# A change to a kernel

A Trainium2 kernel in raw Bass. Each change is traced through the code before it is run; then its result is given, and at the end why.

## The inputs

From the reference program:

~~~python
D_MODEL = 1024
BATCH = 1
SEQ = 256
DEPTH = 2
D_MIX = D_MODEL
W_GROUP = D_MIX // 4
HEAD_DIM = 64
ROT_DIM = HEAD_DIM // 4
ROPE_THETA = 500000.0
Q_BLOCK = 128
EPS = 1e-6
DSA_HEADS = W_GROUP // HEAD_DIM
IDX_HEADS = 8
IDX_DIM = 32
IDX_ROT = IDX_DIM // 4
DSA_TOPK = 256
NSA_HEADS = W_GROUP // HEAD_DIM
CMP_LEN = 32
CMP_STRIDE = 16
SLC_BLOCK = 64
SLC_TOPN = 16
WINDOW = 512
CONV_WIDTH = 3
POOL_GROUPS = 4
POOL_WINDOWS = (2, 4, 8, 16)
POOL_CH = W_GROUP // POOL_GROUPS
D_IN = sum(w for _, w in IN_SPLITS)
take_rows = jax.vmap(lambda a, i: a[i])
GRID_W = 64
CTX_LEN = 256
D_FF = 2816
GLA_HEADS = 4
GLA_DK = 64
GLA_DV = 128
GLA_QK = GLA_HEADS * GLA_DK
GLA_V = GLA_HEADS * GLA_DV
GLA_RANK = 16
GLA_TAU = 16.0
GLA_CHUNK = 64
MLA_HEADS = 4
MLA_D_NOPE = 128
MLA_D_ROPE = 64
MLA_D_V = 128
MLA_D_CQ = 384
MLA_D_CKV = 128
MLA_SCALE = (MLA_D_NOPE + MLA_D_ROPE) ** -0.5
NA_HEADS = 16
NA_HEAD_DIM = 64
NA_KH = 8
NA_KW = 16
ROPE_BASE = 10000.0
N_EVEN = (DEPTH + 1) // 2
def setup_inputs(seed=0):
    out = dict(first_inputs(seed))
    for name, value in second_inputs(seed + 1).items():
        if name != "x":
            out[name + "_2"] = value
    return out
def setup_inputs(seed=0):
    import zlib
    import numpy as np
    out = dict(_drawn_inputs(seed))
    spreads = {}
    factors = {'pe_cmp': 8.0,
     'gla_wg2_b_2': 2.948,
     'gla_norm_g_2': 8.0,
     'mla_q_norm_g_2': 8.0,
     'mla_kv_norm_g_2': 8.0,
     'na_rpb_2': 5.028}
    for name, (base, spread) in spreads.items():
        noise = np.random.default_rng([zlib.crc32(name.encode()), seed]).standard_normal(out[name].shape)
        drawn = base * np.exp(spread * noise) if base else spread * noise
        out[name] = __import__('jax').numpy.asarray(drawn.astype(out[name].dtype))
    for name, factor in factors.items():
        out[name] = (out[name] * factor).astype(out[name].dtype)
    return out
~~~

## The kernel

This version passes the check below. Parts that the changes do not touch are left out, as marked.

~~~python
from contextlib import ExitStack
import numpy as np
import concourse.bass as bass
from concourse import mybir
F32 = mybir.dt.float32
F32R = mybir.dt.float32r
ALU = mybir.AluOpType
ACT = mybir.ActivationFunctionType
AX = mybir.AxisListType.X
P = 128
D = 1024
KT = D // P
T = 256
DEPTH = 2
# ... lines 15 to 18 left out
ALPHA = (2 * DEPTH) ** 0.25
# ... lines 20 to 32 left out
GROUP = 12
ADA_N = 6
def layer_plan():
# ... lines 36 to 40 left out
    after, j = {}, 0
    for u in range(-1, 6):
        after[u] = []
        for _ in range(ADA_AT.get(u, 0)):
# ... lines 45 to 53 left out
def stage_table():
    runs = []
    for l in range(DEPTH):
        runs.append((f"layer{l}", len(PLAN), SLAB))
    for l in range(DEPTH):
# ... lines 59 to 67 left out
START, SIZE, KIND = {}, [], []
for _name, _n, _f in RUNS:
    START[_name] = len(SIZE)
    SIZE += [{"vb": KT * 148}.get(_name, _f)] * _n
    KIND += [kind for kind, _ in PLAN] if _name.startswith("layer") else ["dense"] * _n
for _l in range(DEPTH):
# ... lines 74 to 82 left out
FIRSTS = [START[n] for n in ("ffi100", "even", "ffi200", "ffi110", "odd", "ffi210")]
# ... lines 84 to 112 left out
CONST, CONST_N = columns([("ident", P), ("ones", P), ("permA", P), ("permI", P), ("permM", P), ("pairsum", GROUP)])
C1, C1_N = columns([("ropeA", 2 * T), ("ropeI", 2 * T), ("ropeC", 32), ("tri", T), ("cmpm", 32), ("invc", 2 * T)])
C2, C2_N = columns([("ropeM", 2 * T), ("gmask", 2 * P), ("reset", 2 * T)])
VEC, VEC_N = columns([("norm", DEPTH * KT), ("fnorm", KT), ("conv", DEPTH * 6), ("pscale", DEPTH * 2), ("pe", DEPTH * 32),
                      ("adab", DEPTH * 72), ("c", 2 * KT), ("bg", 4), ("gnorm", 1), ("qnorm", 3), ("kvnorm", 1)])
SML, SML_N = columns([("poolw", DEPTH * 2 * P), ("wg2", 2 * P)])
class Idx:
    def __init__(self, base, reg=None):
        self.base, self.reg = base, reg
    def __add__(self, n):
        return Idx(self.base + n, self.reg)
    @property
    def slot(self):
        return BANKED[self.base] % RING
    @property
    def turn(self):
        return BANKED[self.base] // RING
    @property
    def lent(self):
        return self.base - BANKED[self.base]
    @property
    def d(self):
        return BANKED[self.base]
    @property
    def par(self):
        return self.d % 2
    def count(self, per_group, at_zero):
        return at_zero if self.reg is None else self.reg * per_group + at_zero
def build(nc, a):
    ctx = ExitStack()
    sems = {}
    def sig(name):
        if name not in sems:
            sems[name] = ctx.enter_context(nc.semaphore(name))
        return sems[name]
    with ctx:
        base = [(nc.sbuf_base + 63) // 64 * 64]
        limit = nc.sbuf_usable_end
        def fixed(name, shape, dt=F32):
            n = int(np.prod(shape[1:])) * 4
            t = nc.alloc_sbuf_tensor_at(name, shape, dt, offset=base[0])
            base[0] += (n + 31) // 32 * 32
            return t
        raw_at = base[0]
        raw = fixed("raw", [P, RING, SLAB])
        rest = nc.alloc_sbuf_tensor_at("rest", [P, RING, SLAB], F32R, offset=raw_at)
        wh = fixed("wh", [P, RING, SLAB], F32R)
        x_at = base[0]
        X = fixed("X", [P, KT, 2 * T])
        xh = fixed("xh", [P, KT, 2 * T], F32R)
        xl = fixed("xl", [P, KT, 2 * T], F32R)
        lent = [nc.alloc_sbuf_tensor_at(f"lent{n}", [P, KT, 2 * T], F32, offset=x_at + n * KT * 2 * T * 4)[:, :, T:2 * T]
                for n in range(LENT_RING)]
        AM = [nc.alloc_sbuf_tensor_at(f"AM{d}", [P, 4, 2 * T], F32, offset=x_at + (1 + d) * KT * 2 * T * 4) for d in range(2)]
        const = fixed("const", [P, CONST_N])
        vec = fixed("vec", [P, VEC_N])
        sml = fixed("sml", [P, SML_N])
        mod = fixed("mod", [P, DEPTH, 9, KT, 2])
        tiny = fixed("tiny", [P, 144])
        tiny2 = fixed("tiny2", [P, T])
        one = fixed("one", [P, 1])
        arena0 = base[0]
        ends = {}
        def phase(spec):
            out, o = {}, arena0
            for name, shape, *dt in spec:
                n = (int(np.prod(shape[1:])) * 4 + 31) // 32 * 32
                out[name] = nc.alloc_sbuf_tensor_at(name, shape, dt[0] if dt else F32, offset=o)
                o += n
                ends[name] = o
            assert o <= limit, (spec[0][0], o - limit)
            return out
        def cst(name, tab=None, at=None):
            at, tab = at or CONST, tab or const
            o, n = at[name]
            return tab[:, o:o + n]
        def vcol(name, i, n=1):
            o, _ = VEC[name]
            return vec[:, o + i:o + i + n]
        ident, ones = cst("ident"), cst("ones")
        PS = ctx.enter_context(nc.psum_tensor("PS", [P, 8, 512], F32))
        slab_full = [sig(f"slab_full{s}") for s in range(RING)]
        lent_full = [sig(f"lent_full{s}") for s in range(LENT_RING)]
        hi_done, slab_used = sig("hi_done"), sig("slab_used")
        lo_done = {"dve": sig("lo_done_dve")}
        drained = [sig("drained_even"), sig("drained_odd")]
        chunk_full = [sig(f"chunk_full{s}") for s in range(CHUNK_RING)]
        chunk_used, cond_in, cond_ready = sig("chunk_used"), sig("cond_in"), sig("cond_ready")
        vec_in, const_in, acts_in, acts2_in = sig("vec_in"), sig("const_in"), sig("acts_in"), sig("acts2_in")
        out_stored = sig("out_stored")
        dve_step, act_step = sig("dve_step"), sig("act_step")
        b1 = phase([("CZ", [P, KT, 64]), ("TR", [P, 512]), ("c1", [P, C1_N]), ("MIX", [P, 8, T]), ("SM", [P, 4, 2, T]),
                    ("QK", [P, 7, T]), ("QI", [P, 3, T]), ("PT", [P, 2, 2, 512]), ("AB", [P, P + T]), ("CC", [P, 2, T]), ("CX", [P, 2, T]), ("CB", [P, 2, T]),
                    ("DU", [P, 2, 16 + T]), ("SG", [P, 8, T]), ("VT", [P, 2, T]), ("VW", [P, 2, 148]),
                    ("KC", [P, 2, 16]), ("VC", [16, P]), ("UP", [P, 2, 2 + T]), ("W2", [P, 2, 16 + T])])
        ff = phase([("HH", [P, FH, 2 * T], F32R), ("HL", [P, FH, 2 * T], F32R), ("SQ", [P, KT, 2 * T]),
                    ("HF", [P, 2, 2 * T]), ("SI", [P, 2, 2 * T]), ("NRM", [P, 4, 2 * T]), ("CBR", [P, 2, D])])
        assert ends["W2"] <= ends["NRM"]
        ev = phase([("c2", [P, C2_N]), ("Q", [P, 2, 2 * T]), ("K", [P, 2, 2 * T]), ("LK", [P, 2, 2 * T]),
                    ("V", [P, 4, 512]), ("CQ", [P, 4, 2 * T]), ("RS", [P, 4, 2 * T]),
                    ("W", [P, 12, 2 * T]), ("KDT", [P, 2, 4, P]), ("S", [P, 8, 2, P]),
                    ("OA", [P, 4, 2 * T])])
        ml = phase([("c2_", [P, C2_N]), ("PR", [P, 4, 512]), ("LK_", [P, 2, 2 * T]),
                    ("PTM", [P, 4, 512]), ("CQ_", [P, 4, 2 * T]),
                    ("RS_", [P, 4, 2 * T]), ("SQ_", [P, 4, 2 * T]), ("QN", [P, 4, 2 * T]),
                    ("QR", [P, 2, 2 * T]), ("KN", [P, 4, 2 * T]), ("VM", [P, 4, 512])])
        od = phase([("nmask", [P, 64]), ("RPB", [P, 16, 7, 64]), ("NQ", [P, 8, T]), ("NK", [P, 8, 2 * T]),
                    ("NV", [P, 4, 1024]), ("NP", [P, 4, 512]), ("NPT", [P, 4, 512])])
        def turns_of(name):
            n = next(r[1] for r in RUNS if r[0] == name)
            turns = (n - (START[name] + n == NSLABS)) // 4
            return turns if turns >= 2 else 0
        def runs_of(eng, name, step):
            s0, n = START[name], dict((r[0], r[1]) for r in RUNS)[name]
            turns = turns_of(name)
            if turns:
                with eng.Fori(0, turns) as it:
                    for u in range(4):
                        step(Idx(s0 + u, it), it * 4 + u)
            for k in range(4 * turns, n):
                step(Idx(s0 + k), k)
        def steps_of(name, step):
            for k in range(dict((r[0], r[1]) for r in RUNS)[name]):
                step(Idx(START[name] + k), k)
        def width(i, after):
            turns = 1
            if i.reg is not None:
                turns = next(turns_of(name) for name, n, _ in RUNS if START[name] <= i.base < START[name] + n)
# ... lines 241 to 260 left out
        def act_ahead(act, i):
            n = 0 if i.base - 1 in FIRSTS else 2 if i.base in FIRSTS else next_split(i)
            if n:
                split_hi(act, i + n, width(i, n))
        def dve_ahead(dve, i):
            n = 0 if i.base - 1 in FIRSTS else 2 if i.base in FIRSTS else next_split(i)
# ... lines 267 to 271 left out
        def slab_begin(pe, i):
            wait_split(pe, i)
            if i.d >= 2:
                pe.wait_ge(drained[i.par], i.count(2, i.d // 2))
# ... lines 276 to 342 left out
            dve.reciprocal(out, out).then_inc(ready, 1)
        def act_root(act, out):
            roots["act"] += 1
            act.wait_ge(on["var_ready"], roots["act"])
            act.activation(out, out, ACT.Sqrt).then_inc(on["root_done"], 1)
        def bc(ap, n):
            return ap.unsqueeze(1).broadcast_to([ap.shape[0], n, ap.shape[1]])
        def bl(ap, n):
            return ap.unsqueeze(len(ap.shape)).broadcast_to(list(ap.shape) + [n])
        UNITS = ["SW", "C", "A0", "S1", "W1", "A1"]
        UN = len(UNITS)
        CTX_PARTS = ((0, 1, 2), (3, 4, 5), (6, 7))
        CZ, TR, c1 = b1["CZ"], b1["TR"], b1["c1"]
        SMF = b1["SM"][:, :, :, :].rearrange("p a b c -> p (a b c)")
        CXF = b1["CX"][:, :, :].rearrange("p c t -> p (c t)")
        BLK = b1["PT"][:, 0, 0, :].rearrange("p (v n j) -> p v n j", v=2, n=16)
        ccol = lambda name: cst(name, c1, C1)
        PTC = [b1[n][:, 0:2, :].rearrange("p a t -> p (a t)") for n in ("QI", "CB")]
        SEGS = {"A0": 4, "SW": 8, "C": 8, "S1": 4, "W1": 4, "A1": 4}
        KEYS = {"A0": P, "SW": P, "C": NCMP, "S1": T, "W1": T, "A1": T}
        AL = nc.alloc_sbuf_tensor_at("AL", [P, 1024], F32, offset=ends["CX"] - 4 * T * 4)
        SM3 = [b1["SM"][:, 0:2, :, :].rearrange("p a b c -> p (a b c)"), b1["SM"][:, 2:4, :, :].rearrange("p a b c -> p (a b c)"), AL[:, :]]
        def score_banks(u):
            return (4, 0)[u % 2]
        def segments(u):
# ... lines 368 to 374 stand in the diff
                    ln_sum z_out z_in z_ln ge_in ge_done kq_ready kd_t kdt_done att_out att_masked u_out s_ready og_out oa_done
                    gq_sum gq_sq mg_hi mg_lo mg_ready cq_sq cq_sum cq_ready cq_hi cq_lo qk2_ready rm_out c2_in c3_in qkv_ready""".split()
        on = {n: sig(n) for n in names}
        block = ctx.enter_context(nc.Block())
        STAGE_OF = {base: m for m, steps in CHUNK_STEPS.items() for base, _ in steps}
        ADA = ff["SQ"][:, :, :].rearrange("p (s a) n -> p s (a n)", s=CHUNK_RING)
        CBR = ff["CBR"]
        @block.sync
        def _(sp):
            def load_chunks(base):
                for n in CHUNKS_OF.get(base, ()):
                    m = STAGE_OF[base]
                    if n in (0, CHUNKS_END[0], CHUNKS_END[2]):
                        sp.wait_ge(on["xm_lo"], KT * (m + 1))
                    if n >= CHUNK_RING:
                        sp.wait_ge(chunk_used, n - CHUNK_RING + 1)
                    sp.dma_start(ADA[:, n % CHUNK_RING, :], a["adat"][n]).then_inc(chunk_full[n % CHUNK_RING], 16)
            sp.dma_start(X[:, KT // 2:, 0:T], a["x"][:, KT // 2:, :]).then_inc(acts2_in, 16)
            for name, n, f in RUNS:
                def load(i, k, name=name):
                    if KIND[i.base] in WHOLE:
                        if i.lent >= LENT_RING:
                            sp.wait_ge(slab_used, LENT[i.lent - LENT_RING] + 1)
                        sp.dma_start(lent[i.lent % LENT_RING], a[name][k].rearrange("p (k n) -> p k n", k=KT))\
                            .then_inc(lent_full[i.lent % LENT_RING], 16)
# ... lines 400 to 404 left out
                    src = a[name][bass.ds(k, 1)].rearrange("a p n -> p (a n)") if i.reg is not None else a[name][k]
                    f = SIZE[i.base]
                    sp.dma_start(raw[:, i.slot, 0:f], src[:, 0:f]).then_inc(slab_full[i.slot], 16)
                if name.startswith("layer"):
                    for k in LOAD_ORDER:
                        load(Idx(START[name] + k), k)
                        if START[name] + k == 0:
                            sp.dma_start(const[:, :], a["const"]).then_inc(const_in, 16)
# ... lines 413 to 418 left out
            sp.wait_ge(on["x_chunk"], KT * 7)
# ... lines 420 to 453 left out
        def act_modulate(act, m):
            for k in range(KT):
                act.wait_ge(on["x_chunk"], KT * m + k + 1)
# ... lines 457 to 470 left out
        def dve_modulate(dve, m, norm, centre=None):
            n = WIDTH[m - 1] if m else T
            def take_rest(k):
                if k == 0:
                    dve.wait_ge(on["v_done"], m + 1)
# ... lines 476 to 478 left out
            for k in range(KT):
                norm(k).then_inc(on["x_chunk"], 1)
                if m < 6:
                    if k:
                        take_rest(k - 1)
                    if m and k == 2:
                        split_lo(dve, Idx(FIRSTS[m] + 1), SIZE[FIRSTS[m] + 1])
                if centre is not None and k + 2 < KT:
                    centre(k + 2)
                if m < 6 and k == 0:
                    dve.wait_ge(on["x_chunk"], KT * m + 1)
                    for cols, scale, shift in modulations(m):
                        mm = dve.tensor_scalar(SQ[:, k, cols], X[:, k, cols], scale(k), shift(k), ALU.mult, ALU.add)
                    mm.then_inc(on["v_done"], 1)
            if m < 6:
                take_rest(KT - 1)
        def last_pair(eng, i):
            for par in range(2):
                last = i.d - (i.d - par) % 2
                eng.wait_ge(drained[par], last // 2 + 1)
        def add_residual(dve, m, l, j, i, k, bank, inc):
# ... lines 500 to 505 left out
                mm = dve.scalar_tensor_tensor(out=xk, in0=PS[:, bank, br * T:(br + 1) * T], scalar=g, in1=xk,
                                              op0=ALU.mult, op1=ALU.add)
            if inc:
                mm.then_inc(drained[i.par], 1)
            return mm
        def act_squares(act, m, i, chunks):
            n = WIDTH[m]
            if m in CHUNKS_END:
                act.wait_ge(chunk_used, CHUNKS_END[m])
            late = [slice(k, k + 1) for k in range(chunks.start, chunks.stop)] if chunks.stop == KT else [chunks]
            for part in late:
                if part.stop < chunks.stop:
                    act.wait_ge(on["x6_ready"], 1 if m == 1 else 2)
                else:
                    act.wait_ge(drained[i.par], i.d // 2 + 1)
                act.activation(SQ[:, part, 0:n], X[:, part, 0:n], ACT.Square).then_inc(on["ln_sq"], 1)
        def pool_stats(pool, ch, m, slabs):
            n = WIDTH[m]
            for s, (i, chunks) in enumerate(slabs[:-1]):
                for j, (src, sem, count) in enumerate(((X, drained[i.par], i.d // 2 + 1), (SQ, on["ln_sq"], SQUARES[m] + s + 1))):
                    pool.wait_ge(sem, count)
                    for k in range(chunks.start, chunks.stop):
                        if k == 0:
                            continue
                        ins = pool.tensor_tensor(NRM[:, j, 0:n], src[:, 0, 0:n] if k == 1 else NRM[:, j, 0:n], src[:, k, 0:n], ALU.add)
                        if k < EARLY[m] - 1:
# ... lines 532 to 539 stand in the diff
                    mm = pe.matmul(PS[:, 5 + 2 * j, t:t + 1], NRM[:, j, t * P:(t + 1) * P], ones[:, 0:1], start=True, stop=True)
                mm.then_inc(on["ln_sum"], 1)
            for bank, at in ((4, 120), (6, 128)):
                pe.wait_ge(on["row_ready"], 2 * m + (1 if bank == 4 else 2))
                for t in range(n // P):
# ... lines 545 to 550 stand in the diff
                dve.wait_ge(drained[i.par], i.d // 2 + 1)
            else:
                dve.wait_ge(on["x6_ready"], 1 if m == 1 else 2)
            for j in range(2):
                if j:
                    dve.wait_ge(on["ln_sq"], SQUARES[m + 1] - 7 + k)
                if k == 7 and m in (1, 4):
                    dve.wait_ge(on["ln_sixth"], 2 * (1 if m == 1 else 2) - 1 + j)
                mm = dve.tensor_tensor(NRM[:, j, 0:n], NRM[:, j, 0:n], (X, SQ)[j][:, k, 0:n], ALU.add)
                mm.then_inc(on["ln_all" if k == 7 else "ln_sixth"], 1)
        def post_norm(dve, ch, m):
            n, nt = WIDTH[m], WIDTH[m] // P
            mu, mu2, var = (tiny[:, o:o + nt] for o in (120, 124, 128))
            def centre(k):
                dve.tensor_tensor(X[:, k, 0:n], X[:, k, 0:n], PS[:, 4, 0:n], ALU.subtract).then_inc(on["x_centred"], 1)
            dve.wait_ge(on["ln_in"], 2 * m + 2)
            i, chunks = last_slabs(m)[-1]
            for k in range(chunks.stop - 1, chunks.stop):
                sum_late(dve, m, k)
            dve.wait_ge(on["ln_sum"], 2 * m + 1)
            dve.tensor_scalar(mu, PS[:, 5, 0:nt], 1.0 / D, None, ALU.mult).then_inc(on["row_ready"], 1)
            dve.wait_ge(on["row_ready"], 2 * m + 1)
            ch.after(dve.tensor_tensor(mu2, mu, mu, ALU.mult))
            dve.wait_ge(on["ln_sum"], 2 * m + 2)
            ch.after(dve.scalar_tensor_tensor(out=var, in0=PS[:, 7, 0:nt], scalar=1.0 / D, in1=mu2, op0=ALU.mult, op1=ALU.subtract))
# ... lines 576 to 592 left out
        def act_ffn(act, m):
            l, f, j, n = FFN_STAGES[m]
            act_modulate(act, m)
            for half in range(2):
                def gate(i, k):
                    if i.base not in FIRSTS:
# ... lines 599 to 601 left out
                    if i.base in FIRSTS:
                        act_ahead(act, i)
                    if i.base - 2 in FIRSTS:
# ... lines 605 to 614 left out
        def act_end(act, m):
            act_root(act, tiny[:, 128:128 + WIDTH[m] // P])
            if m < 5:
                split_hi(act, Idx(FIRSTS[m + 1] + 1), SIZE[FIRSTS[m + 1] + 1])
        def pe_ffn(pe, m):
            l, f, j, n = FFN_STAGES[m]
            dense_pair(pe, Idx(FIRSTS[m]), n if m else T, KT * m)
            for k in range(2, FH):
                dense(pe, Idx(FIRSTS[m] + k), 2, KT, xh, xl, 0, n)
# ... lines 624 to 650 left out
        def dve_ffn(dve, ch, m):
            l, f, j, n = FFN_STAGES[m]
            for half in range(2):
                h0 = hidden_before(m, half)
                def hidden(i, k):
                    if i.base not in FIRSTS:
# ... lines 657 to 659 left out
                    dve.tensor_tensor(hf, SI[:, i.par, 0:n], PS[:, 2 * i.par + 1, 0:n], ALU.mult)\
                        .then_inc(drained[i.par], 1)
                    dve.wait_ge(drained[i.par], i.count(2, i.d // 2 + 1))
# ... lines 663 to 670 left out
                    if i.base in FIRSTS:
# ... lines 672 to 692 left out
        def pe_mla(pe, last):
# ... lines 694 to 730 left out
            pe.wait_ge(drained[1 - last.par], (last.d - 1) // 2 + 1)
            scores(0)
            pe.wait_ge(drained[last.par], last.d // 2 + 1)
# ... lines 734 to 813 left out
        def act_even(act, ch):
            act.wait_ge(on["x_chunk"], KT + 1)
# ... lines 816 to 836 left out
            for k in range(9):
# ... lines 838 to 843 left out
                if k == 5:
                    act.wait_ge(drained[1 - i.par], (i.d - 1) // 2 + 1)
# ... lines 846 to 853 left out
                if k >= 7:
                    act.wait_ge(slab_used, i.base + 1)
                    act.activation(ev["RS"][:, 2 * (k - 7):2 * (k - 7) + 2, :], banks(i, 2 * T), ACT.Silu)\
                        .then_inc(drained[i.par], 1)
# ... lines 858 to 867 left out
            for k in range(7):
# ... lines 869 to 873 left out
                if k >= 3:
# ... lines 875 to 880 left out
                    mm.then_inc(drained[i.par], 1)
# ... lines 882 to 890 left out
        def pe_even(pe):
            s0 = START["even"]
            def gate_inputs(d):
                o, _ = SML["wg2"]
# ... lines 895 to 904 left out
            for k in range(9):
# ... lines 906 to 912 left out
                if k == 3:
                    pe.wait_ge(drained[1 - i.par], (i.d - 1) // 2 + 1)
# ... lines 915 to 1010 left out
        def dve_even(dve, ch):
# ... lines 1012 to 1051 left out
            for k in range(9):
                i = Idx(s0 + k)
                dve_ahead(dve, i)
                if k < 7:
# ... lines 1056 to 1065 left out
                    mm.then_inc(drained[i.par], 1)
# ... lines 1067 to 1126 left out
            for k in range(7):
# ... lines 1128 to 1130 left out
                if k < 3:
                    dve.wait_ge(slab_used, i.base + 1)
                    dve.tensor_copy(QN[:, 2 * k:2 * k + 2, :] if k < 2 else ml["QR"][:, :, :], banks(i, 2 * T)).then_inc(drained[i.par], 1)
# ... lines 1134 to 1175 left out
        def pe_pairs(pe, last):
# ... lines 1177 to 1203 left out
            pe.wait_ge(drained[1 - last.par], (last.d - 1) // 2 + 1)
            scores(0)
            pe.wait_ge(drained[last.par], last.d // 2 + 1)
# ... lines 1207 to 1271 left out
        def act_odd(act, ch):
            act.wait_ge(on["x_chunk"], 4 * KT + 1)
# ... lines 1274 to 1276 left out
            for k in range(12):
# ... lines 1278 to 1281 left out
                if k >= 10:
                    act.wait_ge(slab_used, i.base + 1)
                    act.activation(od["NV"][:, :, 256 * (k - 8):256 * (k - 7)], banks(i, 512).rearrange("p a (b n) -> p (a b) n", b=2),
                                   ACT.Copy).then_inc(drained[i.par], 1)
# ... lines 1286 to 1299 left out
        def dve_odd(dve, ch):
            for k in range(12):
# ... lines 1302 to 1307 left out
                    mm = dve.tensor_copy(od["NK"][:, 2 * k:2 * k + 2, :], banks(i, 2 * T))
                elif k < 8:
                    mm = dve.tensor_scalar(od["NQ"][:, 2 * (k - 4):2 * (k - 4) + 2, :], banks(i, T), -(HD ** -0.5), None, ALU.mult)
                else:
                    mm = dve.tensor_copy(od["NV"][:, :, 256 * (k - 8):256 * (k - 7)],
                                         banks(i, 512).rearrange("p a (b n) -> p (a b) n", b=2))
                mm.then_inc(drained[i.par], 1)
                if k == 7:
                    dve.wait_ge(on["c3_in"], 32)
                    rp = od["RPB"][:, :, :, :].rearrange("p h d c -> p (h d) c")
                    dve.tensor_tensor(rp, bc(od["nmask"][:, :], 112), rp, ALU.subtract).then_inc(on["qkv_ready"], 1)
                    dve.wait_ge(on["qkv_ready"], 1)
            dve_pairs(dve, ch)
            dve_out(dve, ch, 4, 1, "oout")
        def scalar_block2(act, ch):
            for m in range(6):
                act_ffn(act, m) if m in FFN_STAGES else (act_even if m == 1 else act_odd)(act, ch)
        def tensor_block2(pe):
            for m in range(6):
                pe_ffn(pe, m) if m in FFN_STAGES else (pe_even if m == 1 else pe_odd)(pe)
        def vector_block2(dve, ch):
            for m in range(6):
                dve_ffn(dve, ch, m) if m in FFN_STAGES else (dve_even if m == 1 else dve_odd)(dve, ch)
        @block.gpsimd
        def _(pool):
# ... lines 1333 to 1338 stand in the diff
            def sum_squares(n):
                for k in range(1, 6):
                    pool.wait_ge(on["sq_ready"], 4 * n + k // 2 + 1)
                    ins = pool.tensor_tensor(tiny2[:, :], M[:, 0, :] if k == 1 else tiny2[:, :], M[:, k, :], ALU.add)
                    ch.after(ins) if k < 5 else ins.then_inc(on["rms_in"], 1)
            for l in range(DEPTH):
                s0 = START[f"layer{l}"]
                if l:
                    sum_squares(l)
                def copied(k):
                    d = BANKED[s0 + PLAN.index(("in", k))]
                    pool.wait_ge(drained[d % 2], d // 2 + 1)
                if l == 0:
                    pool.wait_ge(hi_done, 1)
                    pool.tensor_tensor(k_half(low(Idx(0)), 1), k_half(raw[:, 0, :], 1), k_half(high(Idx(0)), 1).bitcast(F32), ALU.subtract)\
                        .then_inc(on["first_lo"], 1)
                    pool.wait_ge(vec_in, 16)
                    pool.wait_ge(on["late_in"], 2 * 16)
                copied(8)
                copied(9)
                ch.after(pool.tensor_tensor(UP[:, :, 2:], b1["CC"][:, :, :], b1["CX"][:, :, :], ALU.mult))
                tap = b1["CX"]
                for c in range(2):
                    y = M[:, 4 + c, :]
                    ch.after(pool.tensor_scalar(y, UP[:, c, 0:T], vcol("conv", l * 6 + c), None, ALU.mult))
# ... lines 1364 to 1381 left out
                pool.tensor_tensor(M[:, 4:6, :], M[:, 4:6, :], b1["CB"][:, :, :], ALU.mult).then_inc(on["conv_done"], 1)
# ... lines 1383 to 1386 left out
        def _(act):
# ... lines 1388 to 1401 left out
            def turned(l, u):
# ... lines 1403 to 1405 left out
                if UNITS[u] == "C":
                    act.wait_ge(on["conv_done"], l + 1)
                    for blk in range(2):
                        m = act.activation(PTC[blk][0:NCMP, :], PS[0:NCMP, 2 + blk, :], ACT.Copy)
                elif UNITS[u] == "A0":
                    m = act.activation(b1["PT"][:, u % 2, 0, :], PS[:, 2, :], ACT.Copy)
                else:
                    m = act.activation(b1["PT"][:, u % 2, :, :], PS[:, 2:4, :], ACT.Copy)
                m.then_inc(on["pt_copied"], 1)
            def block1(l):
# ... lines 1416 to 1432 left out
                def ada_step(pos, a_):
                    if l == DEPTH - 1 and a_ == ADA_N - 1:
                        act.wait_ge(slab_used, s0 + pos + 1)
                        act.activation(TR[:, :], PS[:, 7, :], ACT.Copy).then_inc(on["tr_ready"], 1)
                for pos, (kind, k) in enumerate(PLAN[:UNITS_AT]):
# ... lines 1438 to 1441 left out
                    if l == 0 and k == 1:
                        act.dma_start(c1[:, :], a["c1"]).then_inc(on["late_in"], 16)
                        act.dma_start(sml[:, :], a["sml"]).then_inc(on["late_in"], 16)
                        act.dma_start(CBR[:, :, :], a["cond"].rearrange("p (b n) -> p b n", b=2)).then_inc(cond_in, 16)
                    if l == 0 and k == 12:
                        o = VEC["c"][0]
                        act.wait_ge(vec_in, 16)
                        act.wait_ge(on["cz_zero"], 1)
# ... lines 1450 to 1463 left out
                    if k in (2, 6, 8, 9, 10, 11):
# ... lines 1465 to 1467 left out
                        dst, src = {6: (b1["VT"], bank(i)), 2: (b1["VW"], bank(i)[:, :, 0:148]), 8: (b1["CC"], bank(i)),
                                    9: (b1["CX"], bank(i)), 10: (b1["DU"][:, :, 16:16 + T], bank(i)), 11: (b1["CB"], bank(i))}[k]
                        act.activation(dst[:, :, :], src, ACT.Copy).then_inc(drained[i.par], 1)
                    if k == 14:
                        softmax_exp(l, 0)
                    if k >= 12:
                        act.wait_ge(slab_used, i.base + 1)
                        act.activation(b1["SG"][:, 2 * (k - 12):2 * (k - 12) + 2, :], bank(i), ACT.Silu)\
                            .then_inc(drained[i.par], 1)
# ... lines 1477 to 1479 left out
                for u in range(UN):
                    turned(l, u)
                    if u == 4:
# ... lines 1483 to 1487 left out
                        if l == DEPTH - 1:
                            act.wait_ge(slab_used, LENT[-1] + 1)
                            act.dma_start(X[:, :, T:2 * T], a["ctx"]).then_inc(on["ctx_in"], 16)
                    if u + 2 < UN:
                        softmax_exp(l, u + 2)
                    if u == 1:
                        act.wait_ge(on["mix_rest"], l + 1)
# ... lines 1495 to 1500 left out
                for k in range(4):
                    i = Idx(s0 + PLAN.index(("out", k)))
                    act_ahead(act, i)
                    if l == DEPTH - 1 and k < 3:
                        if k == 0:
                            act.wait_ge(on["ctx_in"], 16)
# ... lines 1507 to 1511 left out
                    act.wait_ge(drained[i.par], i.d // 2 + 1)
                    squares(k)
            for l in range(DEPTH):
                block1(l)
            split_hi(act, Idx(FIRSTS[0] + 1), SIZE[FIRSTS[0] + 1])
            act_root(act, tiny[:, 120:122])
            scalar_block2(act, ch)
        def turn_group(pe):
            pe.wait_ge(on["tr_ready"], 1)
            o, _ = CONST["pairsum"]
            for c in range(4):
                m = pe.matmul(PS[:, 7, GROUP * c:GROUP * (c + 1)], TR[:, c * P:(c + 1) * P], const[:, o:o + GROUP],
                              start=True, stop=True)
            m.then_inc(on["mod_cols"], 1)
        def ada_slab(pe, l, pos, j):
            i = Idx(START[f"layer{l}"] + pos)
            row = 2 * j
            slab_ = lent[i.lent % LENT_RING]
            if l == 0 and j == 0:
                pe.wait_ge(on["sc_ready"], 1)
            pe.wait_ge(lent_full[i.lent % LENT_RING], 16 * (i.lent // LENT_RING + 1))
            for e in range(2):
                for q in range(4):
                    k = 2 * q + e
                    m = pe.matmul(PS[32 * q:32 * q + 32, 7, l * 256:l * 256 + 256], CZ[:, k, 32 - row:64 - row],
                                  slab_[:, k, :], start=row == 0 and e == 0, stop=j == ADA_N - 1 and e == 1)
            m.then_inc(slab_used, 1)
        @block.tensor
        def _(pe):
            pe.wait_ge(on["one_set"], 1)
            def sum_squares(n):
                parts = (b1["MIX"][:, 0, :], b1["MIX"][:, 1, :]) if n == 0 else (tiny2[:, :], b1["MIX"][:, 6, :], b1["MIX"][:, 7, :])
                for j, part in enumerate(parts):
                    if n == 0:
                        pe.wait_ge(on["sq_folded"], 1)
# ... lines 1547 to 1552 stand in the diff
                m.then_inc(on["rms_sum"], 1)
            def root_rows(n):
                if n == 0:
                    pe.wait_ge(const_in, 16)
                pe.wait_ge(on["rstd_ready"], n + 1)
                for t in range(2):
                    m = pe.matmul(PS[:, 6, t * P:(t + 1) * P], tiny[:, 120 + t:121 + t].broadcast_to([P, P]), ident, start=True, stop=True)
                m.then_inc(on["rms_rows"], 1)
            def first_slab(i, l):
                slab_begin(pe, i)
                for k in range(KT):
                    pe.wait_ge(on["xl_written"], KT * l + k + 1)
                    if l == 0 and k == KT // 2:
                        pe.wait_ge(on["first_lo"], 1)
                    for c in range(2):
                        o = (c * KT + k) * P
                        for j, (w, x) in enumerate(((high(i), xh), (high(i), xl), (low(i), xh))):
                            m = pe.matmul(PS[:, i.par, c * T:(c + 1) * T], w[:, o:o + P], x[:, k, 0:T],
                                          start=k == 0 and c == 0 and j == 0, stop=k == KT - 1 and j == 2, skip_group_check=True)
                m.then_inc(slab_used, 1)
            def second_slab(i):
                for c in range(2):
                    if c == 0:
                        pe.wait_ge(on["half_lo"], 1)
                    else:
                        wait_split(pe, i)
# ... lines 1579 to 1602 left out
            def turn(l, u):
# ... lines 1604 to 1607 left out
                for j in range(1 if kind == "A0" else 2):
                    for g in range(4):
                        if kind == "SW":
                            src = s[:, (g // 2) * 4 + 2 * j + g % 2, :]
                        elif kind == "C":
                            src = s[:, 2 * g + j, :]
                        else:
                            src = s[:, g, j * P:(j + 1) * P]
                        m = pe.transpose(PS[0:NCMP if kind == "C" else P, 2 + j, g * P:(g + 1) * P], src, ident)
                m.then_inc(on["pt_ready"], 1)
            def output(l, u):
# ... lines 1619 to 1623 left out
                A, S, W, C = (lambda j, r: b1["VT"][:, j, r]), (lambda j, r: b1["VT"][:, j, P + r.start:P + r.stop]), \
                    (lambda j, r: b1["VW"][:, j, r]), (lambda j, r: b1["VC"][0:NCMP, r])
                pt = lambda j, r: b1["PT"][:, u % 2, j, 4 * r.start:4 * r.stop]
                ptc = lambda j, r: PTC[j][0:NCMP, 4 * r.start:4 * r.stop]
                parts = [[(S, 0, pt, 0), (W, 0, pt, 1)], [(C, 0, ptc, 0)], [(A, 0, pt, 0)], [(C, 0, ptc, 1), (S, 0, pt, 0), (S, 1, pt, 1)],
                         [(W, 0, pt, 0), (W, 1, pt, 1)], [(A, 0, pt, 0), (A, 1, pt, 1)]][u]
                for n, (v, j, t, b) in enumerate(parts):
                    for par in range(2):
                        r = slice(par * HD, par * HD + HD)
                        m = pe.matmul(PS[r, 4 if u == 5 else 6, 0:T], v(j, r), t(b, r), start=n == 0 and u not in (1, 4),
                                      stop=n == len(parts) - 1 and u not in (0, 3))
                m.then_inc(on["pv_done"], 1)
            def compress(l, i):
                pe.wait_ge(on["roped"], 2 * l + 2)
                pe.wait_ge(on["blk_ready"], l + 1)
                pe.wait_ge(lent_full[i.lent % LENT_RING], 16 * (i.lent // LENT_RING + 1))
                for j in range(16):
                    m = pe.matmul(PS[:, 2, 0:32], lent[i.lent % LENT_RING][:, j // 2, (j % 2) * P:(j % 2) * P + P],
                                  BLK[:, :, :, j], start=j == 0, stop=j == 15)
                m.then_inc(slab_used, 1)
            def token_one(pe, i, n):
                slab_begin(pe, i)
                for tt in range(2):
                    for k in range(KT):
                        for j, (x, w) in enumerate(((xh, high(i)), (xh, low(i)), (xl, high(i)))):
                            m = pe.matmul(PS[:, i.par, tt * 256:tt * 256 + n], x[:, k, tt * P:(tt + 1) * P],
# ... lines 1650 to 1657 stand in the diff
                    i = Idx(s0 + pos)
                    if kind == "cmp":
                        compress(l, i)
                        continue
                    if k == 2 or k == 6:
                        token_one(pe, i, 256 if k == 6 else 148)
                    elif k == 0:
                        first_slab(i, l)
                    elif k == 1 and l == 0:
                        second_slab(i)
                    else:
                        dense_one(pe, i, 1 if k == 7 else 2)
                    if k == 2:
                        for par in range(2):
                            pe.wait_ge(drained[par], (i.d - 2 + par) // 2 + 1)
                        pe.matmul(PS[:, 2, :], perm[0], b1["QI"][:, 0:2, :], start=True, stop=True)
                        pe.matmul(PS[:, 3, 0:T], perm[0], b1["QI"][:, 2, :], start=True, stop=True).then_inc(on["perms_done"], 1)
                    if k == 7:
                        pe.wait_ge(drained[1 - i.par], (i.d - 3) // 2 + 1)
                        pe.wait_ge(drained[i.par], (i.d - 2) // 2 + 1)
                        pe.wait_ge(on["idx_relu"], 2 * l + 2)
                        for j in range(3):
                            pe.matmul(PS[:, 2 + j, :], perm[1], b1["QK"][:, 2 * j:2 * j + 2, :], start=True, stop=True)
                        pe.matmul(PS[:, 5, 0:T], perm[1], b1["QK"][:, 6, :], start=True, stop=True).then_inc(on["perms_done"], 1)
                    if k + 1 in IDX_AT:
                        blk = IDX_AT.index(k + 1)
# ... lines 1684 to 1692 left out
                    if k == 14:
                        pe.wait_ge(on["kc_raw"], l + 1)
# ... lines 1695 to 1701 left out
                pe.wait_ge(on["late_in"], 2 * 16)
                pe.wait_ge(on["pool_in"], l + 1)
                for c in range(2):
                    o, _ = SML["poolw"]
# ... lines 1706 to 1711 left out
                for u in range(UN):
# ... lines 1713 to 1719 left out
                    if l == DEPTH - 1 and u == 4:
# ... lines 1721 to 1735 left out
            for l in range(DEPTH):
                block1(l)
            pe.wait_ge(on["ctx_lo"], 3)
            i = Idx(FIRSTS[0])
            slab_begin(pe, i)
            context_half(pe, i, 0)
            sum_squares(DEPTH)
            pe.wait_ge(drained[1], i.d // 2)
            context_half(pe, i, 1)
            root_rows(DEPTH)
# ... lines 1746 to 1750 left out
        def _(dve):
# ... lines 1752 to 1757 left out
            def soft1(l, u):
# ... lines 1759 to 1764 left out
                src = PS[:, b:b + 2, :].rearrange("p a (g k) -> p (a g) k", k=P if kind in ("SW", "C") else T)[:, :, 0:n]
                nm = tiny[:, 8 * (u % 2):8 * (u % 2) + SEGS[kind]]
                if kind == "C":
                    for blk in range(2):
                        m = dve.scalar_tensor_tensor(out=s.rearrange("p (g b) k -> p b g k", b=2)[:, blk, :, :],
                                                     in0=src.rearrange("p (g b) k -> p b g k", b=2)[:, blk, :, :], scalar=HD ** -0.5,
                                                     in1=bc(ccol("cmpm")[:, 16 * blk:16 * blk + NCMP], 4), op0=ALU.mult, op1=ALU.add)
                    ch.after(m)
                else:
                    bias = {"A0": b1["AB"][:, 0:P], "A1": b1["AB"][:, P:], "SW": ccol("tri")[:, P:2 * P]}.get(kind, ccol("tri"))
                    if kind != "SW":
                        for g in range(SEGS[kind]):
                            m = dve.tensor_tensor_reduce(out=s[:, g, :], in0=src[:, g, :], in1=bias, scale=HD ** -0.5, scalar=-3e38,
# ... lines 1778 to 1781 left out
                    ch.after(dve.scalar_tensor_tensor(out=s, in0=src, scalar=HD ** -0.5, in1=bc(bias, SEGS[kind]),
# ... lines 1783 to 1841 left out
            def rope(l, j):
# ... lines 1843 to 1845 left out
                src = PS[:, 2:4, :] if j == 0 else PS[:, 2:6, :]
                src = src.rearrange("p a b -> p (a b)")[:, 0:nch * T].rearrange("p (c t) -> p c t", t=T)
                dve.tensor_tensor(src, src, bc(cs[:, T:2 * T], nch), ALU.mult)
                ch.after(dve.tensor_tensor(t[:, :, :], t[:, :, :], bc(cs[:, 0:T], nch), ALU.mult))
                dve.tensor_tensor(t[:, :, :], t[:, :, :], src, ALU.add).then_inc(on["roped"], 1)
# ... lines 1851 to 1861 left out
            def block1(l):
# ... lines 1863 to 1878 left out
                def scaled_lo(k):
                    dve.wait_ge(on["rms_out"], KT * l + k + 1)
                    dve.wait_ge(on["xm_written"], KT * l + k + 1)
                    dve.tensor_tensor(xl[:, k, 0:T], M[:, k, :], xh[:, k, 0:T].bitcast(F32), ALU.subtract)\
                        .then_inc(on["xl_written"], 1)
# ... lines 1884 to 1895 left out
                def mod_group():
                    dve.wait_ge(on["mod_cols"], 1)
# ... lines 1898 to 1900 left out
                    src = PS[:, 7, 0:4 * GROUP].rearrange("p (q c s b) -> p q s c b", q=2, c=2, b=2)
                    for half in range(2):
                        m = dve.tensor_tensor(out[:, half, :, :, :], src[:, half, :, :, :],
# ... lines 1904 to 1907 left out
                for pos, (kind, k) in enumerate(PLAN[:UNITS_AT]):
# ... lines 1909 to 1912 left out
                    if k == 3:
                        if l == 0:
                            dve.wait_ge(on["late_in"], 2 * 16)
# ... lines 1916 to 1934 left out
                    if k in (0, 1, 3, 4, 5, 7):
                        m.then_inc(drained[i.par], 1)
                    if k == 3:
                        dve.wait_ge(drained[1 - i.par], (i.d - 1) // 2 + 1)
# ... lines 1939 to 1957 left out
                    if k == 13:
# ... lines 1959 to 1963 left out
                        m.then_inc(on["kc_raw"], 1)
                        dve.wait_ge(on["kc_raw"], l + 1)
# ... lines 1966 to 1970 left out
                dve.wait_ge(drained[i.par], i.d // 2 + 1)
# ... lines 1972 to 1978 left out
                dve.wait_ge(on["conv_done"], l + 1)
                soft1(l, 2)
                dve.tensor_tensor(M[:, 4:6, :], M[:, 4:6, :], b1["SG"][:, 4:6, :], ALU.mult).then_inc(on["mix_rest"], 1)
# ... lines 1982 to 1995 left out
                if l == DEPTH - 1:
                    mod_group()
                    dve.wait_ge(on["mod_final"], 1)
                for k in range(4):
                    i = Idx(s0 + PLAN.index(("out", k)))
                    dve_ahead(dve, i)
                    if l == DEPTH - 1 and k < 3:
                        part = CTX_PARTS[k]
                        both = slice(part[0], part[-1] + 1)
                        if k == 0:
                            dve.wait_ge(on["ctx_in"], 16)
# ... lines 2007 to 2015 left out
                    m.then_inc(drained[i.par], 1)
                for par in range(2):
                    last = i.d - (i.d - par) % 2
                    dve.wait_ge(drained[par], last // 2 + 1)
            for l in range(DEPTH):
                block1(l)
            split_lo(dve, Idx(FIRSTS[0] + 1), SIZE[FIRSTS[0] + 1])
# ... lines 2023 to 2060 left out
def constants():
# ... lines 2062 to 2066 left out
    cc, sc_, _ = rope_tables(ang(np.arange(16) * 16 + 31, inv(500000.0, 8)), 64, 16)
# ... lines 2068 to 2073 left out
    const = np.concatenate([np.eye(P), np.ones((P, P)), pa, pi, pm, pairsum], 1)
# ... lines 2075 to 2086 left out
    out = {"const": const, "c1": c1, "c2": c2, "nmask": nmask}
    assert const.shape[1] == CONST_N and c1.shape[1] == C1_N and c2.shape[1] == C2_N
    return {n: np.ascontiguousarray(v, dtype=np.float32) for n, v in out.items()}
def pack(x, norm_w, w_in, w_out, conv_w, pe_cmp, w_cmp_k, w_cmp_v, pool_w, pool_scale, final_norm_w,
# ... lines 2091 to 2101 left out
    for l in range(DEPTH):
# ... lines 2103 to 2118 left out
    for l in range(DEPTH):
# ... lines 2120 to 2146 left out
    cols_of = [by_feature(norm_w), by_feature(final_norm_w), by_feature(conv_w), by_feature(pool_scale),
               np.concatenate([np.concatenate([pe_cmp[l].T, pe_cmp[l].T], 0) for l in range(DEPTH)], 1),
# ... lines 2149 to 2152 left out
    pw = np.zeros((P, DEPTH, 2, P), pool_w.dtype)
    for l in range(DEPTH):
# ... lines 2155 to 2173 left out
~~~

## The check

Each version is built for the chip and then run in the instruction-level simulator with its race detector on. The run must end, and the outputs must be finite and agree with the reference within bounds. A version can fail by a data race, a semaphore race, a deadlock, NaN or inf, wrong values, a read of memory that it has not written, or a refusal by the build. The simulator fills memory that was never written with NaN and refuses most reads of bytes that still belong to an earlier tile.

## Change 1, to the kernel above

~~~diff
--- before.py
+++ after.py
@@ -368,7 +368,7 @@
             n = KEYS[UNITS[u]]
             w = 16 if UNITS[u] == "C" else n
             return SM3[u % 3][:, 0:SEGS[UNITS[u]] * w].rearrange("p (g k) -> p g k", k=w)[:, :, 0:n]
-        names = """xl_written mix_rest x_chunk v_done cz_zero tr_ready mod_cols late_in ctx_in kc_raw conv_done
+        names = """pt_zero xl_written mix_rest x_chunk v_done cz_zero tr_ready mod_cols late_in ctx_in kc_raw conv_done
                     sq_ready sq_folded one_set rstd_ready rms_rows first_hi first_lo half_lo rms_in rms_out xm_written perms_done roped blk_ready idx_scores_out idx_relu idx_used scores_out
                     soft_max exp_done p_ready pt_ready pt_copied pv_done o_taken pool_in pool_out var_ready root_done mixh_done x6_ready half_out x_centred row_ready row_out ln_all ln_sixth v_act cq_rstd cq_rows gq_rstd gq_rows qk_ready qb_ready rk_out gq_read m_max m_soft m_exp m_norm m_tr m_copy m_pv m_hi m_lo n_max n_soft n_exp n_norm n_tr n_copy n_pv n_hi n_lo ctx_hi ctx_lo
                     mixl_done gates_e kc_ready rms_sum sc_ready mod_final xm_hi xm_lo x_scaled gate_act h_hi h_lo ln_sq ln_in
@@ -532,8 +532,15 @@
                             ch.after(ins)
                         else:
                             ins.then_inc(on["ln_in"], 1)
+        def fill(pe, bank_, src, n):
+            for _ in range(n):
+                pe.matmul(PS[:, bank_, 0:256], src[:, 0:P], src[:, 0:256], start=True, stop=True)
         def pe_sums(pe, m):
             n = WIDTH[m]
+            if m < 5:
+                nxt = Idx(FIRSTS[m + 1])
+                pe.wait_ge(drained[nxt.par], nxt.d // 2)
+                fill(pe, 2 * nxt.par, const, 3 if n > T else 4)
             for j in range(2):
                 pe.wait_ge(on["ln_all"], 2 * m + j + 1)
                 for t in range(n // P):
@@ -545,6 +552,8 @@
                     mm = pe.matmul(PS[:, bank, t * P:(t + 1) * P], tiny[:, at + t:at + t + 1].broadcast_to([P, P]), ident,
                                    start=True, stop=True)
                 mm.then_inc(on["row_out"], 1)
+            if m < 5:
+                fill(pe, 2 * nxt.par, const, 6 if n > T else 3)
         def sum_late(dve, m, k):
             n, (i, _) = WIDTH[m], last_slabs(m)[-1]
             if k == 7:
@@ -1333,6 +1342,7 @@
             ch = Chain(pool, sig("pool_step"))
             M, W2, DU, UP = b1["MIX"], b1["W2"], b1["DU"], b1["UP"]
             pool.memset(one[:, :], 1.0).then_inc(on["one_set"], 1)
+            pool.memset(b1["PT"][:, 0, 0, :], 0.0).then_inc(on["pt_zero"], 1)
             pool.memset(CZ[:, :, :], 0.0).then_inc(on["cz_zero"], 1)
             pool.memset(DU[:, :, 0:16], 0.0)
             ch.after(pool.memset(UP[:, :, 0:2], 0.0))
@@ -1547,6 +1557,8 @@
                     elif j == 0:
                         pe.wait_ge(on["rms_in"], n)
                     else:
+                        if n < DEPTH and j == 1:
+                            fill(pe, 2, const, 2)
                         pe.wait_ge(on["sq_ready"], 4 * n + 4)
                     for t in range(2):
                         m = pe.matmul(PS[:, 4 + t, 0:1], part[:, t * P:(t + 1) * P], one[:, :], start=j == 0, stop=j == len(parts) - 1)
@@ -1650,8 +1662,13 @@
                                           w[:, k * n:(k + 1) * n], start=k == 0 and j == 0, stop=k == KT - 1 and j == 2)
                 m.then_inc(slab_used, 1)
             def block1(l):
+                if l == 0:
+                    pe.wait_ge(on["pt_zero"], 1)
+                    fill(pe, 2, b1["PT"][:, 0, 0, :], 10)
                 sum_squares(l)
+                fill(pe, 2, const if l else b1["PT"][:, 0, 0, :], 1)
                 root_rows(l)
+                fill(pe, 2, const, 3 if l else 4)
                 s0 = START[f"layer{l}"]
                 perm = (cst("permI"), cst("permA"))
                 for pos, (kind, k) in enumerate(PLAN[:UNITS_AT]):
~~~

### Trace

1. The diff, hunk by hunk.
 - `names` gains `pt_zero`.
 - A new `fill(pe, bank_, src, n)` issues n matmuls into `PS[:, bank_, 0:256]`, with `src[:, 0:P]` stationary and `src[:, 0:256]` moving.
 - `pe_sums`, for m < 5, waits on `drained[nxt.par]` at `nxt.d // 2`, then fills bank `2 * nxt.par` from `const`, 3 or 4 times. It fills again at its end, 6 or 3 times.
 - Pool clears `b1["PT"][:, 0, 0, :]` and increments `pt_zero`.
 - `sum_squares`, in the `else` branch, fills bank 2 twice from `const`.
 - `block1` fills bank 2 ten times from PT for l = 0, once between sums and roots, and 3 or 4 times after the roots.

2. Operands. `const` is F32 [P, CONST_N] and begins with `ident` (128) and `ones` (128), so columns 0:256 exist. `PT[:, 0, 0, :]` is F32 [P, 512]. The stationary operand is 128x128, the moving one 128x256, and the output 256 fp32 = 1024 bytes of a 2048-byte bank. Both inputs have the same dtype and sit in SBUF, and the output is in PSUM. The matmul is legal. The Pool memset writes SBUF, which Pool may do. Every product is finite: zeros, or identity times identity and ones.

3. Is each source written before its first read? For l = 0, `pe.wait_ge(on["pt_zero"], 1)` precedes the ten fills. The semaphore has one increment, attached to the memset itself. The single fill after `sum_squares(0)` uses PT again, because `const if l else ...` chooses PT. The four later fills use `const`, and they follow `root_rows(0)`, which holds `pe.wait_ge(const_in, 16)`. In `sum_squares`, n = 0 takes the `sq_folded` branch, so the `const` fill is reached only for n = 1, long after that wait. The `n < DEPTH` test excludes the call with n = 2. No read comes early.

4. Can a later writer of PT overtake the memset or the fills? The bytes are also `BLK`, which `compress` reads after `blk_ready`, and the softmax transposes land there through `turned`. The `turned` copies are made on transposes that PE issues after the fills. The Trainium skill says MATMULs start and complete in program order, so a signal from a later PE instruction covers the fills, and through PE's wait it covers the memset. The lines writing BLK are left out. Its data is the compression input, and `compress` also waits for `roped` at 2, whose source is the second `perms_done` of slab 7. No printed line writes PT before any PE product. Other b1 names have their own offsets. Of the ff names, `CBR` is loaded during layer 0, but `assert ends["W2"] <= ends["NRM"]` puts it beyond b1. `AL` covers 4096 bytes ending at `ends["CX"]`, which are CC and CX at 2048 bytes each, not PT.

5. Bank 2 in layer 0. Early on, PE uses banks 4 and 5 for sums, 6 for rows, and 0 and 1 for slabs through `i.par`. The first visible other use of bank 2 is `pe.matmul(PS[:, 2, :], perm[0], ...)` with `start=True`, later on the same queue. Its consumer follows `perms_done`. `start=True` resets the written-bits left by the fills and overwrites columns 0:256, so no sum inherits from them.

6. Bank 2 in layer 1: is an earlier reader still active? The late readers in layer 0 are the ACT copies `PS[:, 2:4, :]` for u = 5. PE's `output(0, 5)` reads PT, filled by those copies. Its wait lines are left out, but the value it reads is the copy, so the working kernel must hold PE for `pt_copied`. Those PV products feed `MIX`, and the out slabs consume it. Layer 1's first fill stands after `rms_in` at 1, which follows the residual sums of all those slabs. Score banks for u = 5 start at 0 and span two banks, so they miss bank 2. The `compress` result in bank 2 is guarded by `kc_raw` at k = 14. The bank is free.

7. In `sum_squares(1)` the fill falls between j = 0 and j = 1, inside the open groups of banks 4 and 5. Does its `start=True` clear their bits? The Trainium skill's PSUM page limits the cleared zero region to the 2 KiB bank holding the output, so bank 2 only. The sums continue intact. Bank 6 rows read by DVE after `root_rows` are likewise untouched by the fills that follow.

8. `pe_sums`, the wait. `nxt.par` is `nxt.d % 2`. Take nxt.d = 40 as a trial: par 0, and the wait is `drained[0]` >= 20, meaning even slabs 0 to 38 are drained. For nxt.d = 41 it is `drained[1]` >= 20, odd slabs 1 to 39. That is every earlier slab of the parity, the same value as `pe.wait_ge(drained[i.par], i.count(2, i.d // 2))` in `slab_begin` for `reg` None. Could it wait for something that itself needs `pe_sums`? The slabs counted belong to stage m or earlier. The last of their drains are residual adds, which DVE issues before `post_norm` waits for `ln_sum`. `sum_late` itself waits for the last slab's drain before `ln_all`, and `pe_sums` already needed `ln_all`. No cycle arises. m = 4 reaches `FIRSTS[5]`, the last entry; m = 5 is excluded, and `nxt` is not used there.

9. `pe_sums`, the bank. FFN reads show `PS[:, 2 * i.par + 1, 0:n]`, so a block-2 slab owns banks 2par and 2par+1, while norms use 5, 7, 4 and 6. The fill goes to bank 0 or 2 of the next slab's parity. If the final slab L has d = nxt.d - 1, DVE may still read its bank, but that is the other parity's pair. All slabs of nxt's parity are drained. Is `drained` attached to the last reader? In `add_residual` the increment sits on the final add, and drains are what license reuse in `slab_begin`. The end fills go to the same bank before the next stage's `slab_begin`, and nothing reads it between. The bank assignment of the out slabs is in left-out lines. The printed sums and rows avoid 0 to 3.

10. Mixed increments on `drained`: ACT and DVE both increment it, so could the earlier wait be met by the wrong one? For the counted parity, PE began each slab only after the earlier ones of that parity were drained, so increments are serial and the final one is unique. The next increment of that parity needs slab nxt, which PE issues later. The semaphore has no ambiguity.

11. Neighbours on Pool: the memset runs between `one_set` and `cz_zero`, each with its own semaphore and disjoint memory. ACT's `cz_zero` wait is merely later. The space is unchanged, and one semaphore is added.

12. Weighing: the new fills write only scratch columns in free banks, and their results are never read. The riskiest access is the fill of bank `2 * nxt.par` in `pe_sums`, closed by `pe.wait_ge(drained[nxt.par], nxt.d // 2)`. Next is the reuse of PT, where the left-out BLK writer leaves a small doubt. The forecast is that the version passes.

Verdict before the run: it passes the check (chance of passing: 85 in 100).

### Result

The version passed the check. It also gave the right result on a Trainium2 chip.

## Why change 1 passed

A near version read memory that it had not written, or went out of bounds:

~~~text
RuntimeError: Attempt to read data for sbuf tensor zero_r_95 (id: 52) accessed memory that's potentially conflicting with
  - PT_75 (line 182, 
~~~

From that version to this one (the hunks that bear on the fault; 5 others are left out):

~~~diff
--- before.py
+++ after.py
@@ -211,5 +209,4 @@
                     ("HF", [P, 2, 2 * T]), ("SI", [P, 2, 2 * T]), ("NRM", [P, 4, 2 * T]), ("CBR", [P, 2, D])])
         assert ends["W2"] <= ends["NRM"]
-        zero_r = nc.alloc_sbuf_tensor_at("zero_r", [P, 512], F32R, offset=ends["PT"] - 4 * 512 * 4)
         ev = phase([("c2", [P, C2_N]), ("Q", [P, 2, 2 * T]), ("K", [P, 2, 2 * T]), ("LK", [P, 2, 2 * T]),
                     ("V", [P, 4, 512]), ("CQ", [P, 4, 2 * T]), ("RS", [P, 4, 2 * T]),
@@ -1668,9 +1665,9 @@
                 if l == 0:
                     pe.wait_ge(on["pt_zero"], 1)
-                    fill(pe, 2, zero_r, 22)
+                    fill(pe, 2, b1["PT"][:, 0, 0, :], 10)
                 sum_squares(l)
-                fill(pe, 2, const_r if l else zero_r, 2)
+                fill(pe, 2, const if l else b1["PT"][:, 0, 0, :], 1)
                 root_rows(l)
-                fill(pe, 2, const_r, 5 if l else 8)
+                fill(pe, 2, const, 3 if l else 4)
                 s0 = START[f"layer{l}"]
                 perm = (cst("permI"), cst("permA"))
~~~

The easiest place to break was the source of the first fills, which run before `const` has arrived. Pool writes it with `pool.memset(b1["PT"][:, 0, 0, :], 0.0)`. PE reads it with `fill(pe, 2, b1["PT"][:, 0, 0, :], 10)` after `pe.wait_ge(on["pt_zero"], 1)`, so writer and reader use one tensor name and the wait orders them.

The near version had the same wait but read through `zero_r`, an F32R tensor placed at `ends["PT"] - 4 * 512 * 4`. PT holds 2048 fp32 per partition, 8192 bytes, so that address is PT's own start. The message refuses a read of `zero_r` because its bytes conflict with `PT`. The rule, that most reads must not touch bytes that belong to another tensor, comes from the check and the message. The semaphore does not satisfy it. `const_r` is likely the same kind of alias over `const`, judging by its name, since its definition is not printed; its own fills come after the refused one, so they were not reached (not run alone).

The fills' results are never used. By the Trainium skill's PSUM page, a starting matmul clears written-bits only in its own bank, so the open sums in banks 4 and 5 survive a fill in bank 2. In `pe_sums`, `pe.wait_ge(drained[nxt.par], nxt.d // 2)` frees the bank first.

The trace in hindsight. The forecast was right. Step 3 decided it, by finding writer, wait and reader of the PT bytes. It did not spell out that the name is also the same, which is what the near version got wrong, and step 12 ranked the `pe_sums` bank above it.

Step 6 is false: `rms_in` at 1 "follows the residual sums of all those slabs". Pool's loop stops at k = 5, waiting for `sq_ready` 4 + 2 + 1 = 7; the last part needs 4 + 4 = 8, so only three of the four out slabs are covered. PE's program order and the first three still suffice.

Steps 4, 6 and 9 rested partly on left-out lines (the BLK writer, the waits in `output`, bank use of the out slabs). The simulator pass settles those for the checker, and the chip gave the right result.

To carry over. When added filler matmuls read a borrowed buffer, check that the bytes are written and read under the same tensor name as well as ordered by a semaphore, since this check refuses a read through an overlapping alias whose bytes belong to another tensor.
